# A change to a kernel

A Trainium2 kernel in Tile. Each change is traced through the code before it is run; then its result is given, and at the end why.

## The inputs

From the reference program:

~~~python
D_MODEL = 1024
BATCH = 1
SEQ = 256
DEPTH = 1
N_ATTN_HEADS = 8
HEAD_DIM = 64
ATTN_WIDTH = N_ATTN_HEADS * HEAD_DIM
ROT_DIM = HEAD_DIM // 4
ROPE_THETA = 500000.0
MOBA_BLOCK = 256
MOBA_TOP_K = 3
Q_CHUNK = 64
SSM_WIDTH = D_MODEL // 2
SSM_GROUP = 16
N_SSM_GROUPS = SSM_WIDTH // SSM_GROUP
SSM_STATE = 64
DT_MIN = 1e-3
DT_MAX = 1e-1
D_FF = 2816
CONV_WIDTH = 3
IN_WIDTH = 3 * ATTN_WIDTH + SSM_WIDTH + 2 * D_MODEL
LN_EPS = 1e-5
DEEPNORM_ALPHA = (2.0 * DEPTH) ** 0.25
DEEPNORM_BETA = (8.0 * DEPTH) ** -0.25
NEG_INF = -1e30
kernel_name = 'moba_s5_gated_hybrid_deepnorm_block'
~~~

The reference program's inputs, by name, type and shape:

~~~text
x: float32 [1, 256, 1024]
w_in: float32 [1, 1024, 4096]
w_attn_proj: float32 [1, 512, 1024]
ssm_a_re: float32 [1, 32, 64]
ssm_a_im: float32 [1, 32, 64]
ssm_log_dt: float32 [1, 32]
ssm_b_re: float32 [1, 32, 64, 16]
ssm_b_im: float32 [1, 32, 64, 16]
ssm_c_re: float32 [1, 32, 16, 64]
ssm_c_im: float32 [1, 32, 16, 64]
ssm_d: float32 [1, 32, 16]
w_glu: float32 [1, 512, 512]
w_ssm_proj: float32 [1, 512, 1024]
w_out: float32 [1, 1024, 1024]
ln1_g: float32 [1, 1024]
ln1_b: float32 [1, 1024]
w_up: float32 [1, 1024, 5632]
conv_w: float32 [1, 3, 5632]
conv_b: float32 [1, 5632]
w_down: float32 [1, 2816, 1024]
ln2_g: float32 [1, 1024]
ln2_b: float32 [1, 1024]
~~~

## The kernel

This version passes the check below. Parts that the changes do not touch are left out, as marked.

~~~python
import math
from contextlib import ExitStack
import numpy as np
import concourse.bass as bass
import concourse.tile as tile
from concourse import mybir
from concourse._compat import with_exitstack
F32 = mybir.dt.float32
F32R = mybir.dt.float32r
I32 = mybir.dt.int32
AF = mybir.ActivationFunctionType
ALU = mybir.AluOpType
AX = mybir.AxisListType
PSUM = bass.MemoryType.PSUM
MU, AD, SU = ALU.mult, ALU.add, ALU.subtract
P = 128
D = 1024
S = 256
KD = D // P
NH = 8
DH = 64
ROPE_THETA = 500000.0
DFF = 2816
NF = DFF // P
PAIRS = 16
NCH = S // 2
# ... lines 27 to 33 left out
C_X, C_U, C_Q, C_K, C_V, C_G = 0, 2, 6, 10, 14, 18
C_GLU, C_AP, C_SP, C_OUT, C_UP, C_DN = 34, 36, 40, 44, 52, 96
N_CHUNK = 118
_COLS = {}
# ... lines 38 to 54 left out
def _free(ap):
    n = 1
    for d in ap.shape[1:]:
        n *= d
    return n
def _in_psum(ap):
    return ap.space == PSUM
def _region(ap):
    if _in_psum(ap):
        return (ap.tensor.name, 0, P, 0, 512)
    row = ap.ap[0][0]
    lo = ap.offset % row
    return (ap.tensor.name, ap.offset // row, ap.offset // row + ap.ap[0][1],
            lo, lo + sum((n - 1) * s for s, n in ap.ap[1:]) + 1)
class Op:
    __slots__ = ("i", "eng", "fn", "cost", "dur", "func", "dma", "preds", "succs", "start", "end", "pr", "lat")
class Recorder:
# ... lines 72 to 78 stand in the diff
        o.dur, o.dma = dur, dur is not None
        o.preds, o.succs = set(), []
# ... lines 81 to 102 stand in the diff
    SETS = {"Sin": ("t",), "Exp": ("e",), "Tanh": ("e", "g"), "Gelu_apprx_tanh": ("g",)}
    @staticmethod
    def latency(p, o):
        if p.dma:
            return 0.05
        if p.eng == o.eng:
            return {"PE": 0.0, "SP": 0.0}.get(p.eng, 0.06)
# ... lines 110 to 121 stand in the diff
            if not left[o.i]:
                cand[o.eng].append(o.i)
        done = 0
        while done < len(ops):
            best = None
            for e in engs:
                if cand[e]:
                    t = max(free[e], min(ready_at[i] for i in cand[e]))
                    if best is None or t < best[0]:
                        best = (t, e)
            t, e = best
            c = cand[e]
            if e == "SP":
# ... lines 135 to 140 stand in the diff
            if o.func in self.SETS and table not in self.SETS[o.func]:
                table = self.SETS[o.func][0]
                cost += 1.3
            t = max(t, ready_at[i])
# ... lines 145 to 152 stand in the diff
            for j in o.succs:
                ready_at[j] = max(ready_at[j], o.end + self.latency(o, ops[j]))
                left[j] -= 1
                if not left[j]:
                    cand[ops[j].eng].append(j)
        return max(o.end for o in ops)
    def backward(self, key):
        ops = self.ops
        left = [len(o.succs) for o in ops]
        tail = [0.0] * len(ops)
        engs = sorted({o.eng for o in ops})
        free = dict.fromkeys(engs, 0.0)
        cand = {e: [o.i for o in ops if o.eng == e and not left[o.i]] for e in engs}
        late = [0.0] * len(ops)
        dma = 0.0
        done = 0
        while done < len(ops):
            best = None
            for e in engs:
                if cand[e]:
                    t = max(free[e], min(tail[i] for i in cand[e]))
                    if best is None or t < best[0]:
                        best = (t, e)
            t, e = best
            c = cand[e]
            i = min((i for i in c if tail[i] <= t + 0.02), key=lambda i: (key[i], -i))
            c.remove(i)
            o = ops[i]
            t = max(t, tail[i])
# ... lines 182 to 188 stand in the diff
            done += 1
            for j in o.preds:
                tail[j] = max(tail[j], f + self.latency(ops[j], o))
                left[j] -= 1
                if not left[j]:
                    cand[ops[j].eng].append(j)
        return late
    def order(self, rounds=4, verbose=False):
        for o in self.ops:
            for j in o.preds:
                self.ops[j].succs.append(o.i)
# ... lines 200 to 212 stand in the diff
                o.start = s
        return sorted(range(len(self.ops)), key=lambda i: (start[i], i))
class Vec:
# ... lines 216 to 234 stand in the diff
        self._do("tensor_tensor_scan", o, [a, b], (a, b, init, op0, op1), {}, _free(o), self.unit)
    def tensor_reduce(self, o, a, ax, op):
        self._do("tensor_reduce", o, [a], (a, ax, op), {}, _free(a), self.unit)
    def reciprocal(self, o, a):
        self._do("reciprocal", o, [a], (a,), {}, _free(o), 8 * self.unit)
    def bn_stats(self, o, a):
        self._do("bn_stats", o, [a], (a,), {}, _free(a), self.unit)
    def bn_aggr(self, o, a):
        self._do("bn_aggr", o, [a], (a,), {}, _free(a), self.unit)
    def memset(self, o, v):
        self._do("memset", o, [], (v,), {}, _free(o), self.unit)
class Gps(Vec):
    eng, unit, base = "Pool", 2.2e-3, 0.11
    def tensor_scalar(self, o, a, s1, s2, op0, op1=None):
        fast = op0 == MU and op1 == AD
        kw = dict(op0=op0) if op1 is None else dict(op0=op0, op1=op1)
        ins = [a] + [s for s in (s1, s2) if s is not None and not isinstance(s, (float, int))]
        self._do("tensor_scalar", o, ins, (a, s1, s2), kw, _free(o), 1.0e-3 if fast else 3.6e-3)
    def memset(self, o, v):
        f = self.real.memset
        self.rec.add(self.eng, lambda: f(o, v), [o], [], 0.03 + 0.85e-3 * _free(o))
class Act:
    def __init__(self, rec, real):
        self.rec, self.real = rec, real
    def activation(self, o, a, func, bias=None, scale=None, accum_out=None):
        kw, ins, outs = {}, [a], [o]
        cost = _free(o) * 0.833e-3 + (0.051 if _in_psum(a) else 0.093)
        for name, v in (("bias", bias), ("scale", scale)):
            if v is not None:
                kw[name] = v
                if not isinstance(v, float):
                    ins.append(v)
                    cost += 0.093
        if accum_out is not None:
            kw["accum_out"] = accum_out
            outs.append(accum_out)
            cost += 0.09
        f = self.real.activation
        self.rec.add("ACT", lambda: f(o, a, func, **kw), outs, ins, cost, func=func.name)
    def copy(self, o, a, scale=None):
        self.activation(o, a, AF.Copy, scale=scale)
# ... lines 276 to 287 stand in the diff
                     4 * n / 2400 + 0.005)
# ... lines 289 to 308 stand in the diff
        return pool.tile([P, *shape], dt, tag=name, name=name)
    banks = [ps.tile([P, 512], F32, tag=f"bank{i}", name=f"bank{i}") for i in range(8)]
    class Ring:
        def __init__(self, items):
            self.items, self.n = items, -1
        def __call__(self):
            self.n += 1
            return self.items[self.n % len(self.items)]
    J, AT, S5 = banks[0:2], banks[2:5], banks[5:8]
    pj, at, s5 = Ring(J), Ring(AT), Ring(S5)
    pjw = Ring([J[0], S5[0], J[1], S5[1], S5[2]])
    pju = Ring([J[0]] + S5)
    NRAW, NHI = 3, 4
    raw = Ring([sb(f"raw{i}", 1024) for i in range(NRAW)])
    hilo = Ring([(sb(f"wh{i}", 1024, dt=F32R), sb(f"wl{i}", 1024, dt=F32R)) for i in range(NHI)])
# ... lines 324 to 345 stand in the diff
    qT, kT = sb("qT", 4, S), sb("kT", 4, S)
    vt = sb("vt", 2, 512)
    ath, atl = athl[:, 0], athl[:, 1]
    gt = sb("gt", 16, S)
    qk = Ring([sb(f"qk{i}", NH, DH) for i in range(2)])
    ra, rb = sb("ra", NH, 16), sb("rb", NH, 16)
# ... lines 352 to 358 stand in the diff
    def again(t, shape):
        n = len(t.shape)
        names = " ".join("abcdef"[:n - 1])
        f = t.rearrange(f"p {names} -> p ({names})") if n > 2 else t
        total = 1
        for d in shape:
            total *= d
        f = f[:, 0:total]
        if len(shape) > 1:
            names = "abcdef"[:len(shape)]
            f = f.rearrange(f"p ({' '.join(names)}) -> p {' '.join(names)}",
                            **dict(zip(names[1:], shape[1:])))
        return f
    cv4 = [again(t, (2, S)) for t in qk.items]
    tmp = {"cvv": Ring([cv4[0][:, i] for i in range(2)]), "cvg": Ring([cv4[1][:, i] for i in range(2)]),
           "mb": Ring([again(t, (S,)) for t in er.items])}
    ff = Ring([(athl[:, 0, i], athl[:, 1, i]) for i in range(4)])
    def col(name):
        a, b = _COLS[name]
# ... lines 378 to 384 stand in the diff
        return sb(f"ty{tiny_n[0]}", *(shape or (PAIRS,)), dt=dt)
    def ts(o, i, s1, op0, s2=None, op1=None):
        V.tensor_scalar(o, i, s1, s2, op0=op0, op1=op1)
    tt, stt = V.tensor_tensor, V.scalar_tensor_tensor
    series = [[1.0 / math.factorial(i) for i in range(NT)],
              [(-1.0) ** i / math.factorial(2 * i + 1) for i in range(NT)],
              [2.0 * (-1.0) ** i / math.factorial(2 * i) for i in range(NT)]]
    hc, hx, hy = (again(t, (3, PAIRS, NT)) for t in (sgr, sc, sd))
    G.memset(hx, 0.0)
# ... lines 394 to 401 stand in the diff
        V.tensor_tensor_scan(f(hy), f(hx), f(hc), 0.0, MU, AD)
    t1, t2, t3, ti = tiny(), tiny(), tiny(), tiny(dt=I32)
    def over_n(ap):
        return ap.unsqueeze(2).to_broadcast([P, PAIRS, NT - 1])
    def exact_exp(o, x):
        ts(t1, x, -104.0, ALU.max, 89.0, ALU.min)
        ts(t2, t1, math.log2(math.e), MU, MAGIC, AD)
        ts(t2, t2, MAGIC, SU)
        stt(t1, t2, -0.693145751953125, t1, MU, AD)
        stt(hx[:, 0, :, 1:], over_n(t2), -1.42860682030941723e-6, over_n(t1), MU, AD)
        horner(0, 1)
        ts(t3, t2, -126.0, ALU.max, 126.0, AD)
# ... lines 414 to 457 left out
    tt(nn[:, 1], a[:, 1], b[:, 0], SU)
    tt(zz[:, 2], nn, two(rden), MU)
    tt(pa_, zz[:, 1:3], four(zz[:, 1, 0]), MU)
    tt(pb_, zz[:, 1:3], four(zz[:, 1, 1]), MU)
    for k, m in ((1, 0), (0, 3)):
        tt(zz[:, m, 0], pa_[:, k, 0], pb_[:, k, 1], SU)
        tt(zz[:, m, 1], pa_[:, k, 1], pb_[:, k, 0], AD)
    ts(zn, zz[:, 1::2], -1.0, MU)
    tt(mag2, mag, mag, MU)
# ... lines 467 to 504 stand in the diff
        return ap.rearrange("p k i -> p i k").unsqueeze(3).to_broadcast([P, PAIRS, 2, 16])
    def bc_k(ap):
        return ap.unsqueeze(2).to_broadcast([P, PAIRS, 2, 16])
    bre, bim, cre, cim = (c3(n) for n in ("bre", "bim", "cre", "cim"))
    ikh = (PAIRS, 2, 16)
    def e_tilde(ri, eng, t0, t1_):
        b0, b1, op = ((bre, bim, SU), (bim, bre, AD))[ri]
        a, b = again(t0, ikh), again(t1_, ikh)
        eng.tensor_tensor(a, bc_h(zz[:, 0::2, 0]), bc_k(b0), MU)
        eng.tensor_tensor(b, bc_h(zz[:, 0::2, 1]), bc_k(b1), MU)
        for g in range(2):
            r = slice(64 * g, 64 * g + 64)
            eng.tensor_tensor(et[ri][r, :, :, g], a[r], b[r], op)
    def gamma(ri):
        b0, b1 = ((cre, cim), (cim, cre))[ri]
# ... lines 520 to 526 left out
    for g in range(2):
        r = slice(64 * g, 64 * g + 64)
        A.copy(gm[r, 0, :, 0, g], cre[r])
        A.copy(gm[r, 1, :, 0, g], cim[r], scale=-1.0)
    cidx = col("cidx").unsqueeze(1).to_broadcast([P, 4, NCH])
    def tables(un):
        tab = slice(8 * (un // 2) + un % 2, 8 * (un // 2) + 8, 2)
        def bc_c(ap):
            return ap[:, tab].unsqueeze(2).to_broadcast([P, 4, NCH])
        G.tensor_tensor(gk, cidx, bc_c(tau), MU)
        G.tensor_scalar(gk, gk, 1.0, MAGIC, op0=MU, op1=AD)
        G.tensor_scalar(gk, gk, 1.0, -MAGIC, op0=MU, op1=AD)
        G.tensor_tensor(ga, cidx, bc_c(tau_h), MU)
        G.tensor_tensor(gb, cidx, bc_c(tau_l), MU)
# ... lines 541 to 568 stand in the diff
        acc = proj_tok(c0)
        for t in range(2):
            s = qk()
            pt = acc[t].rearrange("p (h d) -> p h d", h=NH)
            A.copy(s, pt)
            def tb(tab, lo_, hi_):
                return tab[:, 16 * t + lo_:16 * t + hi_].unsqueeze(1).to_broadcast([P, NH, hi_ - lo_])
            tt(ra, pt[:, :, 0:16], tb(rcos, 0, 16), MU)
            tt(rb[:, :, 0:8], pt[:, :, 8:16], tb(rsin, 0, 8), MU)
            tt(rb[:, :, 8:16], pt[:, :, 0:8], tb(rsin, 8, 16), MU)
# ... lines 579 to 584 left out
    def e_operand(mm):
        pt = s5()
        for k in range(4):
            m, ri = 2 * mm + k // 2, k % 2
# ... lines 589 to 591 left out
    def toeplitz(half):
        pt = s5()
# ... lines 594 to 605 left out
        for par in range(2):
            r0 = slice(64 * par, 64 * par + 32)
            r1 = slice(64 * par + 32, 64 * par + 64)
            tt(tz[r0, ms, 0:32], pv[r0, :, par, 0], di[r0, ms], AD)
            V.tensor_copy(tz[r0, ms, 32:64], pv[r0, :, par, 1])
            tt(tz[r1, ms, 32:64], pv[r1, :, par, 0], di[r1, ms], AD)
    y = again(et[0], (4, S))
    def ssm_unit(un):
        big, par = un // 2, un % 2
        pairs = [8 * big + 2 * k + par for k in range(4)]
        r = slice(64 * par, 64 * par + 64)
        pe = [s5(), s5()]
        for ri in range(2):
            for k, i in enumerate(pairs):
# ... lines 620 to 626 stand in the diff
        tt(sc, ct, ei_, MU)
        tt(sa, sa, sb_, AD)
        tt(sc, sc, sd, SU)
        for src, dst in ((sa, sgr), (sc, sgi)):
            for k, i in enumerate(pairs):
                V.tensor_tensor_scan(dst[:, k], mag2[:, i:i + 1].to_broadcast([P, NCH]),
                                     src[:, k], 0.0, MU, AD)
        G.tensor_tensor(ga, ct, sgi, MU)
        G.tensor_tensor(gb, st, sgr, MU)
        G.tensor_tensor(hi_[:, :, 1:], ga, gb, AD)
# ... lines 637 to 656 stand in the diff
        for par in range(2):
            h = 2 * hp + par
            r = slice(64 * par, 64 * par + 64)
            sc_ = at()
            T.matmul(sc_[:, 0:P], qT[r, hp, 0:P], kT[r, hp, 0:P], start=True, stop=True)
            T.matmul(sc_[:, P:3 * P], qT[r, hp, P:S], kT[r, hp, 0:S], start=True, stop=True)
            s3 = sc_[:, 0:3 * P].rearrange("p (a b) -> p a b", a=3)
            p_, pT, mx, nmx, sums, rs = pr()
            tt(s3[:, 0:3:2], s3[:, 0:3:2], mask, AD)
            V.tensor_reduce(mx, s3, AX.X, ALU.max)
            tt(mx[:, 1:2], mx[:, 1:2], mx[:, 2:3], ALU.max)
            ts(nmx, mx[:, 0:2], -0.125, MU)
# ... lines 669 to 672 left out
            ts(p_[:, 0], p_[:, 0], rs[:, 0:1], MU)
            ts(p_[:, 1:3], p_[:, 1:3], rs[:, 1:2], MU)
            pt = at()
            for b in range(3):
                T.transpose(pt[:, b * P:(b + 1) * P], p_[:, b], eye)
            A.copy(pT, pt[:, 0:3 * P])
            if po is None:
                po = at()
            hc_ = slice(DH * h, DH * h + DH)
            T.matmul(po[r, 0:S], vt[:, 0, hc_], pT[:, 0:S], start=True, stop=False)
            T.matmul(po[r, P:S], vt[:, 1, hc_], pT[:, S:3 * P], start=False, stop=True)
        split_to(ath[:, hp], atl[:, hp], po[:, :S])
# ... lines 685 to 693 stand in the diff
    rope_T(C_Q, qT)
    rope_T(C_K, kT)
    for half in range(2):
        toeplitz(half)
    v_acc = proj_tok(C_V)
# ... lines 699 to 708 stand in the diff
    sh, sl = shl[:, 0], shl[:, 1]
    for k in range(4):
        split_to(yh[:, k], yl[:, k], y[:, k])
    for cc in range(2):
        hi, lo = chunk(C_GLU + cc)
# ... lines 714 to 722 stand in the diff
            split_to(sh[:, m], sl[:, m], th_)
    mh, ml = xh, xl
    for cc in range(4):
        ah, al = chunk(C_AP + cc)
        bh, bl = chunk(C_SP + cc)
        for mi in range(2):
# ... lines 729 to 737 stand in the diff
            stt(ma, mb, 0.5, ma, op0=MU, op1=AD)
            split_to(mh[:, m], ml[:, m], ma)
    xa, sx, lnb = (again(t, (n, D)) for t, n in ((el, 2), (gm, 2), (gt, 4)))
    for t in range(2):
        SP.dma_start(xa[:, t], xtok[t])
        G.tensor_scalar(xa[:, t], xa[:, t], ALPHA, 0.0, op0=MU, op1=AD)
    nrm = Ring([(sb(f"mv{i}", 2), sb(f"ve{i}", 1), sb(f"rsd{i}", 1), sb(f"nq{i}", 1)) for i in range(2)])
    sts = Ring([sb(f"st{i}", 4, 6) for i in range(2)])
    def norm_scalars(st):
        mv, ve, rs, nq = nrm()
        V.bn_aggr(mv, st)
        ts(ve, mv[:, 1:2], EPS, AD)
        G.tensor_tensor(rs, ve, mhalf, ALU.pow)
        ts(nq, rs, rs, MU, ve, MU)
# ... lines 752 to 757 stand in the diff
    NQ = [(0, 0, 512), (1, 512, 768), (2, 768, 1024)]
    wo = []
    for nh in range(2):
        wo.append([chunk(C_OUT + 4 * nh + kk) for kk in range(4)])
        for t in range(2):
            s = slice(t * P, (t + 1) * P)
            for k, n0, n1 in NQ:
# ... lines 765 to 848 stand in the diff
def _pack(i):
    f = np.float32
    def c(a):
        return np.asarray(a)
    x = c(i["x"])[0]
    w_in = c(i["w_in"])[0]
    def kouter(a, kt):
        k, n = a.shape
        return a.reshape(k // (kt * P), kt, P, n).transpose(0, 2, 1, 3).reshape(-1, P, kt * n)
# ... lines 858 to 864 left out
    up = np.stack([upv, upg], axis=1).reshape(-1, P, 1024)
# ... lines 866 to 899 left out
    small = np.concatenate([parts[n] for n in _COLS], axis=1)
# ... lines 901 to 903 left out
def kernel(**inputs):
# ... lines 905 to 908 left out
    args = [nc.dram_tensor(n, a.shape, mybir.dt.from_np(a.dtype), kind="ExternalInput").ap()
# ... lines 910 to 915 left out
~~~

## The check

Each version is built for the chip and then run in the instruction-level simulator with its race detector on. The run must end, and the outputs must be finite and agree with the reference within bounds. A version can fail by a data race, a semaphore race, a deadlock, NaN or inf, wrong values, a read of memory that it has not written, or a refusal by the build. The simulator fills memory that was never written with NaN and refuses most reads of bytes that still belong to an earlier tile. Tile gives a tile its slot at its first write; tiles of one tag take their slots in the order in which the code first writes them, while other ready work may be reordered; a deadlock over slots is found when the kernel is built. The race detector takes semaphore waits and drains, with what follows from them, as order. Queue order serves between TensorE's matmuls and transposes, except in the row-tile case below; on another engine it does not order a compute instruction's write after an earlier compute instruction's read, whatever the distance. It also counts as data races, when nothing orders them, two engines on one PSUM bank and 32-partition quadrant, reads included; two matmuls from different row tiles of one tiling mode into one bank and quadrant; and two Pool instructions in which different Q7 cores both read or both write the same 16 partitions, the cores being counted from each operand's start partition. A wait on an engine's compute instruction covers its earlier compute instructions. Most reads of SBUF or PSUM bytes last written under another tensor's name are refused, padding included.

## Change 1, to the kernel above

~~~diff
--- before.py
+++ after.py
@@ -72,7 +72,6 @@
     def __init__(self):
         self.ops = []
         self.mem = {}
-        self.bank = {}
     def add(self, eng, fn, outs, ins, cost, dur=None, func=None):
         o = Op()
         o.i, o.eng, o.fn, o.cost, o.func = len(self.ops), eng, fn, cost, func
@@ -81,22 +80,19 @@
         for write, aps in ((False, ins), (True, outs)):
             for ap in aps:
                 t, p0, p1, a, b = _region(ap)
+                psum = _in_psum(ap)
                 log = self.mem.setdefault(t, [])
                 keep = []
                 for e in log:
                     q0, q1, c, d, j, w = e
                     if q0 < p1 and p0 < q1 and c < b and a < d:
-                        if (w or write) and j != o.i:
+                        if (w or write or (psum and self.ops[j].eng != eng)) and j != o.i:
                             o.preds.add(j)
                         if write and p0 <= q0 and q1 <= p1 and a <= c and d <= b:
                             continue
                     keep.append(e)
                 keep.append((p0, p1, a, b, o.i, write))
                 self.mem[t] = keep
-                if eng == "PE" and write:
-                    if t in self.bank:
-                        o.preds.add(self.bank[t])
-                    self.bank[t] = o.i
         o.preds.discard(o.i)
         self.ops.append(o)
         return o
@@ -110,12 +106,12 @@
         if p.eng == "PE":
             return 0.20
         return 0.10
-    def forward(self, key):
+    def forward(self, key, wait=0.0):
         ops = self.ops
         left = [len(o.preds) for o in ops]
         ready_at = [0.0] * len(ops)
         engs = sorted({o.eng for o in ops})
-        free = dict.fromkeys(engs, 0.0)
+        free = dict.fromkeys(engs, 0.6)
         cand = {e: [] for e in engs}
         table, dma = None, 0.0
         for o in ops:
@@ -135,6 +131,9 @@
                 i = min(c)
             else:
                 i = min((i for i in c if ready_at[i] <= t + 0.02), key=lambda i: (key[i], i))
+                if wait:
+                    until = t + wait * ops[i].cost
+                    i = min((i for i in c if ready_at[i] <= until), key=lambda i: (key[i], i))
             c.remove(i)
             o = ops[i]
             cost = o.cost
@@ -145,8 +144,8 @@
             o.start = t
             free[e] = t + cost
             if o.dma:
-                dma = max(dma, t + cost + 1.2) + o.dur
-                o.end = dma + 0.6
+                dma = max(dma, t + cost + 0.65) + o.dur
+                o.end = dma + 0.85
             else:
                 o.end = t + cost
             done += 1
@@ -182,7 +181,7 @@
             if o.dma:
                 dma = max(dma, t) + o.dur
                 free[e] = t + o.cost
-                f = dma + 1.8 + o.cost
+                f = dma + 1.5 + o.cost
             else:
                 free[e] = f = t + o.cost
             late[i] = -f
@@ -200,13 +199,13 @@
         best = None
         key = [o.i for o in self.ops]
         for r in range(rounds):
-            end = self.forward(key)
-            if verbose:
-                print("round", r, "model", round(end, 1))
-            if best is None or end < best[0]:
-                best = (end, [o.start for o in self.ops])
-            late = self.backward([-o.end for o in self.ops])
-            key = late
+            for wait in (0.0, 0.2, 0.4, 0.6):
+                end = self.forward(key, wait)
+                if verbose:
+                    print("round", r, wait, "model", round(end, 1))
+                if best is None or end < best[0]:
+                    best = (end, [o.start for o in self.ops])
+            key = self.backward([-o.end for o in self.ops])
         start = best[1]
         if verbose:
             for o, s in zip(self.ops, start):
@@ -216,19 +215,20 @@
     eng, unit, base = "DVE", 1.04e-3, 0.066
     def __init__(self, rec, real):
         self.rec, self.real = rec, real
-    def _do(self, name, o, ins, args, kw, n, rate):
+    def _do(self, name, o, ins, args, kw, n, rate, more=0.0):
         f = getattr(self.real, name)
-        self.rec.add(self.eng, lambda: f(o, *args, **kw), [o], ins, self.base + n * rate)
+        self.rec.add(self.eng, lambda: f(o, *args, **kw), [o], ins, self.base + more + n * rate)
     def tensor_tensor(self, o, a, b, op):
         self._do("tensor_tensor", o, [a, b], (a, b, op), {}, _free(o), self.unit)
     def scalar_tensor_tensor(self, o, a, s, b, op0, op1):
         ins = [a, b] + ([] if isinstance(s, float) else [s])
-        self._do("scalar_tensor_tensor", o, ins, (a, s, b), dict(op0=op0, op1=op1), _free(o), self.unit)
+        self._do("scalar_tensor_tensor", o, ins, (a, s, b), dict(op0=op0, op1=op1), _free(o), self.unit,
+                 0.06 * (len(ins) - 2))
     def tensor_scalar(self, o, a, s1, s2, op0, op1=None):
         ins = [a] + [s for s in (s1, s2) if s is not None and not isinstance(s, (float, int))]
         kw = dict(op0=op0) if op1 is None else dict(op0=op0, op1=op1)
         self._do("tensor_scalar", o, ins, (a, s1, s2), kw, _free(o),
-                 self.unit * (1.0 if _in_psum(a) else 0.5))
+                 self.unit * (1.0 if _in_psum(a) else 0.5), 0.06 * (len(ins) - 1))
     def tensor_copy(self, o, a):
         self._do("tensor_copy", o, [a], (a,), {}, _free(o), self.unit * (1.0 if _in_psum(a) else 0.5))
     def tensor_tensor_scan(self, o, a, b, init, op0, op1):
@@ -276,12 +276,16 @@
 class Pe:
     def __init__(self, rec, real):
         self.rec, self.real = rec, real
-    def mm3(self, o, lh, ll, rh, rl, start, stop):
-        def fn():
-            self.real.matmul(o, lh, rh, start=start, stop=False)
-            self.real.matmul(o, lh, rl, start=False, stop=False)
-            self.real.matmul(o, ll, rh, start=False, stop=stop)
-        self.rec.add("PE", fn, [o], [lh, ll, rh, rl], 3 * (0.002 + _free(o) / 2400))
+    def passes(self, groups):
+        for n in range(max(len(g[1]) for g in groups)):
+            for o, ps_ in groups:
+                for k, (l, r) in enumerate(ps_[n]):
+                    start = n == 0 and k == 0
+                    stop = n == len(ps_) - 1 and k == len(ps_[n]) - 1
+                    self.product(o, l, r, start, stop)
+    def product(self, o, l, r, start, stop):
+        self.rec.add("PE", lambda: self.real.matmul(o, l, r, start=start, stop=stop), [o], [l, r],
+                     0.002 + _free(o) / 2400)
     def matmul(self, o, l, r, start, stop):
         n = max(_free(o), 128)
         self.rec.add("PE", lambda: self.real.matmul(o, l, r, start=start, stop=stop), [o], [l, r],
@@ -289,20 +293,20 @@
     def transpose(self, o, a, eye):
         self.rec.add("PE", lambda: self.real.transpose(o, a, eye), [o], [a, eye], 0.109)
 class Dma:
-    def __init__(self, rec, real, eng):
-        self.rec, self.real, self.eng = rec, real, eng
+    def __init__(self, rec, real):
+        self.rec, self.real = rec, real
     def dma_start(self, o, a):
         sb_in, sb_out = a.space != bass.MemoryType.DRAM, o.space != bass.MemoryType.DRAM
         n = _free(o if sb_out else a) * P * 4
-        self.rec.add(self.eng, lambda: self.real.dma_start(o, a), [o] if sb_out else [],
-                     [a] if sb_in else [], 0.45 if self.eng == "SP" else 0.1, dur=n / 330e3)
+        self.rec.add("SP", lambda: self.real.dma_start(o, a), [o] if sb_out else [],
+                     [a] if sb_in else [], 0.45, dur=n / 330e3)
 @with_exitstack
 def block_kernel(ctx: ExitStack, tc: tile.TileContext, w, xtok, small, lnv, out):
     nc = tc.nc
     rec = Recorder()
     V, G = Vec(rec, nc.vector), Gps(rec, nc.gpsimd)
     A, T = Act(rec, nc.scalar), Pe(rec, nc.tensor)
-    SP, AQ = Dma(rec, nc.sync, "SP"), Dma(rec, nc.scalar, "ACT")
+    SP = Dma(rec, nc.sync)
     pool = ctx.enter_context(tc.tile_pool(name="pool", bufs=1))
     ps = ctx.enter_context(tc.tile_pool(name="ps", bufs=1, space=PSUM))
     def sb(name, *shape, dt=F32):
@@ -324,22 +328,30 @@
     def split_to(hi, lo, src):
         A.copy(hi, src)
         V.tensor_tensor(lo, src, hi.bitcast(F32), SU)
-    def chunk(i, pieces=1, ring=hilo):
+    def chunk(i, pieces=1, between=None):
         r = raw()
-        hi, lo = ring()
+        hi, lo = hilo()
         n = 1024 // pieces
         for j in range(pieces):
             s = slice(j * n, (j + 1) * n)
             SP.dma_start(r[:, s], w[i][:, s])
+            if between is not None:
+                between(j)
             split_to(hi[:, s], lo[:, s], r[:, s])
         return hi, lo
+    def three(w_, x_, ks, x_late=False):
+        w_, x_ = [w_(k) for k in ks], [x_(k) for k in ks]
+        hh_ = [(a[0], b[0]) for a, b in zip(w_, x_)]
+        wl_ = [(a[1], b[0]) for a, b in zip(w_, x_)]
+        xl_ = [(a[0], b[1]) for a, b in zip(w_, x_)]
+        return [hh_, wl_, xl_] if x_late else [hh_, xl_, wl_]
     sml = sb("sml", N_COLS)
     xh, xl = sb("xh", KD, S, dt=F32R), sb("xl", KD, S, dt=F32R)
     yhl, shl = sb("yhl", 2, 4, S, dt=F32R), sb("shl", 2, 4, S, dt=F32R)
     athl = sb("athl", 2, 4, S, dt=F32R)
     et = [sb("et0", PAIRS, 2, 2, 16), sb("et1", PAIRS, 2, 2, 16)]
     gm = sb("gm", 2, PAIRS, 3, 2, 16)
-    ctab, stab = sb("ctab", 4, 4, NCH), sb("stab", 4, 4, NCH)
+    ctab, stab = sb("ctab", 2, 4, NCH), sb("stab", 2, 4, NCH)
     uc = sb("uc", 8, NCH)
     el = sb("el", 8, 2, P)
     tz, di = sb("tz", 8, 64), sb("di", 8, 32)
@@ -352,7 +364,7 @@
     sa, sb_, sc, sd = (sb(n, 4, NCH) for n in ("sa", "sb", "sc", "sd"))
     sgr, sgi = sb("sgr", 4, NCH), sb("sgi", 4, NCH)
     ga, gb, gk = (sb(n, 4, NCH) for n in ("ga", "gb", "gk"))
-    hr_, hi_ = sb("hr", 4, NCH + 1), sb("hi", 4, NCH + 1)
+    hri = [(sb(f"hr{i}", 4, NCH + 1), sb(f"hi{i}", 4, NCH + 1)) for i in range(2)]
     er = Ring([sb(f"er{i}", 2, 2, 2, 32) for i in range(2)])
     pr = Ring([(sb(f"p{i}", 3, P), sb(f"pT{i}", 3 * P), sb(f"mx{i}", 3), sb(f"nmx{i}", 2),
                 sb(f"sums{i}", 2), sb(f"rs{i}", 2)) for i in range(2)])
@@ -378,7 +390,42 @@
         return sml[:, a:b]
     eye = col("eye")
     mhalf, halfpi = sb("mhalf", 1), sb("halfpi", 1)
-    AQ.dma_start(sml[:, 0:48], small[:, 0:48])
+    G.memset(mhalf, -0.5)
+    G.memset(halfpi, math.pi / 2)
+    A.copy(sb("idle", 1), halfpi)
+    u_acc = J + S5[0:2]
+    xr = gt
+    def x_piece(k0, k1):
+        SP.dma_start(again(xr, (KD * S,))[:, k0 * S:k1 * S], w[C_X + k0 // 4][:, k0 % 4 * S:((k1 - 1) % 4 + 1) * S])
+    x_piece(0, 1)
+    behind = []
+    def after(kk):
+        def f(j):
+            if kk == 0 and j == 0:
+                x_piece(1, 2)
+                SP.dma_start(sml[:, 0:48], small[:, 0:48])
+            elif kk < 3 and j:
+                x_piece(2 * kk + 2, 2 * kk + 4)
+        return f
+    for kk in range(4):
+        hi, lo = chunk(C_U + kk, pieces=2, between=after(kk))
+        for h in range(2):
+            split_to(xh[:, 2 * kk + h], xl[:, 2 * kk + h], xr[:, 2 * kk + h])
+        now = []
+        for h in range(2):
+            kt = 2 * kk + h
+            for m in range(4):
+                c = slice(h * 512 + m * P, h * 512 + (m + 1) * P)
+                o = u_acc[m][:, :S]
+                T.product(o, hi[:, c], xh[:, kt], kt == 0, False)
+                now.append((o, hi[:, c], xl[:, kt], False, False))
+                now.append((o, lo[:, c], xh[:, kt], False, kt == KD - 1))
+        for args in behind:
+            T.product(*args)
+        behind = now
+    for args in behind:
+        T.product(*args)
+    SP.dma_start(sml[:, 48:], small[:, 48:])
     tiny_n = [0]
     def tiny(*shape, dt=F32):
         tiny_n[0] += 1
@@ -394,8 +441,6 @@
     for k, cs_ in enumerate(series):
         for j in range(NT):
             G.memset(hc[:, k, :, j], cs_[NT - 1 - j])
-    G.memset(mhalf, -0.5)
-    G.memset(halfpi, math.pi / 2)
     def horner(k0, k1):
         def f(t):
             return t[:, k0:k1].rearrange("p k i n -> p (k i n)")
@@ -467,38 +512,19 @@
     ts(tau, th, 1.0 / math.pi, MU)
     ts(tau_h, tau, 1.5 * 2.0 ** 7, AD, 1.5 * 2.0 ** 7, SU)
     tt(tau_l, tau, tau_h, SU)
-    xhf, xlf = again(xh, (KD * S,)), again(xl, (KD * S,))
-    u_acc = J + S5[0:2]
-    for kk in range(4):
-        if kk % 2 == 0:
-            xr = raw()
-        for h in range(2):
-            kt = 2 * kk + h
-            o = (kt % 4) * S
-            s = slice(kt * S, (kt + 1) * S)
-            AQ.dma_start(xr[:, o:o + S], w[C_X + kk // 2][:, o:o + S])
-            split_to(xhf[:, s], xlf[:, s], xr[:, o:o + S])
-        hi, lo = chunk(C_U + kk, pieces=2)
-        if kk == 2:
-            SP.dma_start(sml[:, 48:], small[:, 48:])
-        for h in range(2):
-            kt = 2 * kk + h
-            for m in range(4):
-                c = slice(h * 512 + m * P, h * 512 + (m + 1) * P)
-                T.mm3(u_acc[m][:, :S], hi[:, c], lo[:, c], xh[:, kt], xl[:, kt], kt == 0, kt == KD - 1)
     for q in range(4):
         for i4 in range(4):
             i = 4 * q + i4
             for j in range(2):
                 b0 = 64 * (i % 2) + 32 * j
                 src = u_acc[q][32 * i4:32 * i4 + 32, j:S:2]
-                (V.tensor_copy if j else A.copy)(uc[b0:b0 + 32, i // 2], src)
+                (V.tensor_copy if q % 2 else A.copy)(uc[b0:b0 + 32, i // 2], src)
     for ri in range(2):
         G.memset(et[ri], 0.0)
     G.memset(gm, 0.0)
     G.memset(tz, 0.0)
-    G.memset(hr_[:, :, 0:1], 0.0)
-    G.memset(hi_[:, :, 0:1], 0.0)
+    for t in hri[0] + hri[1]:
+        G.memset(t[:, :, 0:1], 0.0)
     def c3(name):
         return col(name).rearrange("p (i h) -> p i h", i=PAIRS)
     def bc_h(ap):
@@ -541,28 +567,29 @@
         G.tensor_tensor(ga, ga, gk, SU)
         G.tensor_tensor(ga, ga, gb, AD)
         V.tensor_scalar(ga, ga, 0.5, -0.5, op0=ALU.min, op1=ALU.max)
-        A.activation(stab[:, un], ga, AF.Sin, scale=6.283185)
+        A.activation(stab[:, un % 2], ga, AF.Sin, scale=6.283185)
         V.tensor_scalar(gk.bitcast(I32), ga.bitcast(I32), 0x7FFFFFFF, None, op0=ALU.bitwise_and)
-        A.activation(ctab[:, un], gk, AF.Sin, scale=-6.283185, bias=halfpi)
+        A.activation(ctab[:, un % 2], gk, AF.Sin, scale=-6.283185, bias=halfpi)
     e_tilde(0, V, sa, sb_)
     e_tilde(1, G, ga, gb)
     tables(0)
     gamma(0)
     gamma(1)
-    for un in range(1, 4):
-        tables(un)
+    tables(1)
     G.tensor_tensor(di, col("eye32").unsqueeze(1).to_broadcast([P, 8, 32]),
                     col("d").unsqueeze(2).to_broadcast([P, 8, 32]), MU)
     def proj_tok(c0):
         acc = [pj(), pj()]
         for kk in range(4):
             hi, lo = chunk(c0 + kk)
-            for h in range(2):
-                kt = 2 * kk + h
-                for t in range(2):
-                    s = slice(t * P, (t + 1) * P)
+            for n in range(3):
+                for h in range(2):
+                    kt = 2 * kk + h
                     c = slice(h * 512, (h + 1) * 512)
-                    T.mm3(acc[t], xh[:, kt, s], xl[:, kt, s], hi[:, c], lo[:, c], kt == 0, kt == KD - 1)
+                    for t in range(2):
+                        s = slice(t * P, (t + 1) * P)
+                        l, r = ((xh, hi), (xl, hi), (xh, lo))[n]
+                        T.product(acc[t], l[:, kt, s], r[:, c], kt == 0 and n == 0, kt == KD - 1 and n == 2)
         return acc
     rcos, rsin = col("rcos"), col("rsin")
     def rope_T(c0, oT):
@@ -620,7 +647,8 @@
                 T.matmul(pe[ri][:, k * P:(k + 1) * P], el[r, i // 2, ri], uc[r, i // 2],
                          start=True, stop=True)
         er_, ei_ = (p.rearrange("p (a c) -> p a c", a=4) for p in pe)
-        ct, st = ctab[:, un], stab[:, un]
+        ct, st = ctab[:, un % 2], stab[:, un % 2]
+        hr_, hi_ = hri[par]
         tt(sa, ct, er_, MU)
         tt(sd, st, er_, MU)
         tt(sb_, st, ei_, MU)
@@ -637,20 +665,29 @@
         tt(sa, ct, sgr, MU)
         tt(sb_, st, sgi, MU)
         tt(hr_[:, :, 1:], sa, sb_, SU)
-        py = s5()
-        for k, i in enumerate(pairs):
-            o = py[r, k * P:(k + 1) * P]
-            def g_(ri):
-                return gm[:, ri, i, 1:3].rearrange("p m g h -> p (m g h)")
-            T.matmul(o, g_(1), hi_[:, k, 0:NCH], start=True, stop=False)
-            T.matmul(o, g_(0), hr_[:, k, 0:NCH], start=False, stop=False)
-            T.matmul(o, tz[r, i // 2], uc[r, i // 2], start=False, stop=True)
-        for k, i in enumerate(pairs):
-            for j in range(2):
-                b0 = 64 * par + 32 * j
-                c0 = 32 * (i % 4)
-                A.activation(y[c0:c0 + 32, i // 4, j:S:2],
-                             py[b0:b0 + 32, k * P:(k + 1) * P], AF.Gelu_apprx_tanh)
+    def ssm_out(big):
+        py = [s5(), s5()]
+        for k in range(4):
+            def terms(par):
+                i = 8 * big + 2 * k + par
+                r = slice(64 * par, 64 * par + 64)
+                hr_, hi_ = hri[par]
+                def g_(ri):
+                    return gm[:, ri, i, 1:3].rearrange("p m g h -> p (m g h)")
+                return [(g_(1), hi_[:, k, 0:NCH]), (g_(0), hr_[:, k, 0:NCH]), (tz[r, i // 2], uc[r, i // 2])]
+            both = [terms(0), terms(1)]
+            for n in range(3):
+                for par in range(2):
+                    T.matmul(py[par][64 * par:64 * par + 64, k * P:(k + 1) * P], *both[par][n],
+                             start=n == 0, stop=n == 2)
+        for k in range(4):
+            for par in range(2):
+                i = 8 * big + 2 * k + par
+                for j in range(2):
+                    b0 = 64 * par + 32 * j
+                    c0 = 32 * (i % 4)
+                    A.activation(y[c0:c0 + 32, i // 4, j:S:2],
+                                 py[par][b0:b0 + 32, k * P:(k + 1) * P], AF.Gelu_apprx_tanh)
     mask = col("mask").unsqueeze(1).to_broadcast([P, 2, P])
     def attention(hp):
         po = None
@@ -685,9 +722,8 @@
     def gate(m):
         hi, lo = chunk(C_G + m)
         acc = pj()
-        for kt in range(KD):
-            c = slice(kt * P, (kt + 1) * P)
-            T.mm3(acc[:, :S], hi[:, c], lo[:, c], xh[:, kt], xl[:, kt], kt == 0, kt == KD - 1)
+        T.passes([(acc[:, :S], three(lambda k: (hi[:, k * P:(k + 1) * P], lo[:, k * P:(k + 1) * P]),
+                                     lambda k: (xh[:, k], xl[:, k]), range(KD)))])
         A.activation(gt[:, m], acc[:, :S], AF.Tanh, scale=0.5)
     for mm in range(4):
         e_operand(mm)
@@ -699,10 +735,15 @@
     for t in range(2):
         A.copy(vt[:, t], v_acc[t])
     for q in range(4):
+        if q == 2:
+            ssm_out(0)
+            tables(2)
+            tables(3)
         ssm_unit(q)
         attention(q)
         for m in range(4 * q, 4 * q + 4):
             gate(m)
+    ssm_out(1)
     def flat(t):
         return t.rearrange("p a s -> p (a s)")
     yh, yl = yhl[:, 0], yhl[:, 1]
@@ -714,9 +755,10 @@
         for mi in range(2):
             m = 2 * cc + mi
             acc = pj()
-            for kt in range(4):
-                c = slice(kt * 256 + mi * P, kt * 256 + (mi + 1) * P)
-                T.mm3(acc[:, :S], hi[:, c], lo[:, c], yh[:, kt], yl[:, kt], kt == 0, kt == 3)
+            def wk(k):
+                c = slice(k * 256 + mi * P, k * 256 + (mi + 1) * P)
+                return hi[:, c], lo[:, c]
+            T.passes([(acc[:, :S], three(wk, lambda k: (yh[:, k], yl[:, k]), range(4), True))])
             th_ = tmp["cvv"]()
             A.activation(th_, acc[:, :S], AF.Tanh, scale=0.5)
             stt(th_, th_, 1.0, y[:, m], op0=AD, op1=MU)
@@ -729,9 +771,10 @@
             m = 2 * cc + mi
             pa, pb = pjw(), pjw()
             for acc, wh_, wl_, rh, rl in ((pa, ah, al, ath, atl), (pb, bh, bl, sh, sl)):
-                for kt in range(4):
-                    c = slice(kt * 256 + mi * P, kt * 256 + (mi + 1) * P)
-                    T.mm3(acc[:, :S], wh_[:, c], wl_[:, c], rh[:, kt], rl[:, kt], kt == 0, kt == 3)
+                def wk(k):
+                    c = slice(k * 256 + mi * P, k * 256 + (mi + 1) * P)
+                    return wh_[:, c], wl_[:, c]
+                T.passes([(acc[:, :S], three(wk, lambda k: (rh[:, k], rl[:, k]), range(4), True))])
             ma, mb = tmp["cvg"](), tmp["mb"]()
             stt(ma, gt[:, m], 1.0, pa[:, :S], op0=AD, op1=MU)
             stt(mb, gt[:, 8 + m], 1.0, pb[:, :S], op0=AD, op1=MU)
@@ -752,6 +795,8 @@
         ts(nq, nq, -0.5, MU, 1.5, AD)
         ts(rs, rs, nq, MU)
         return mv[:, 0:1], rs
+    for i in range(4):
+        SP.dma_start(lnb[:, i], lnv[i:i + 1, :].to_broadcast([P, D]))
     hh, hl = again(yhl, (KD, S)), again(shl, (KD, S))
     st = [sts(), sts()]
     acc_m = [AT, [J[1], S5[0], S5[1]]]
@@ -765,84 +810,89 @@
                 if n0 // 512 != nh:
                     continue
                 o = acc_m[t][k][:, 0:n1 - n0]
-                for kt in range(KD):
+                def wk(kt):
+                    c0 = (kt % 2) * 512 + n0 % 512
                     hi, lo = wo[nh][kt // 2]
-                    c0 = (kt % 2) * 512 + n0 % 512
-                    c = slice(c0, c0 + n1 - n0)
-                    T.mm3(o, mh[:, kt, s], ml[:, kt, s], hi[:, c], lo[:, c], kt == 0, kt == KD - 1)
+                    return hi[:, c0:c0 + n1 - n0], lo[:, c0:c0 + n1 - n0]
+                T.passes([(o, [[(r, l) for l, r in q] for q in
+                               three(wk, lambda kt: (mh[:, kt, s], ml[:, kt, s]), range(KD), True)])])
                 stt(sx[:, t, n0:n1], o, 0.5, xa[:, t, n0:n1], op0=MU, op1=AD)
                 V.bn_stats(st[t][:, k], sx[:, t, n0:n1])
-    l1g, l1b = col("l1g"), col("l1b")
-    h32 = [again(sa, (4, P)), again(sb_, (4, P))]
-    for t in range(2):
-        mean, rstd = norm_scalars(st[t][:, 0:3])
-        for hf_ in range(2):
-            c = slice(512 * hf_, 512 * hf_ + 512)
-            ts(sx[:, t, c], sx[:, t, c], mean, SU, rstd, MU)
+    l1b = col("l1b")
+    dg = [again(t, (P,)) for t in (sa, sb_)]
+    pt4 = AT + J[0:1]
     for t in range(2):
         s = slice(t * P, (t + 1) * P)
-        for hf_ in range(2):
-            pt = pju()
-            for k in range(4):
-                kt = 4 * hf_ + k
-                T.transpose(pt[:, k * P:(k + 1) * P], sx[:, t, kt * P:(kt + 1) * P], eye)
-            for k in range(4):
-                kt = 4 * hf_ + k
-                o, i = h32[hf_][:, k], pt[:, k * P:(k + 1) * P]
-                g_, b_ = l1g[:, kt:kt + 1], l1b[:, kt:kt + 1]
-                if k % 2:
-                    A.activation(o, i, AF.Identity, scale=g_, bias=b_)
-                else:
-                    ts(o, i, g_, MU, b_, AD)
-            for k2 in range(2):
-                ks = slice(4 * hf_ + 2 * k2, 4 * hf_ + 2 * k2 + 2)
-                src = h32[hf_][:, 2 * k2:2 * k2 + 2]
-                split_to(hh[:, ks, s], hl[:, ks, s], src)
-    for i in range(4):
-        SP.dma_start(lnb[:, i], lnv[i:i + 1, :].to_broadcast([P, D]))
-    for t in range(2):
-        G.tensor_tensor(xa[:, t], sx[:, t], lnb[:, 0], MU)
+        mean, rstd = norm_scalars(st[t][:, 0:3])
+        for c in (slice(0, 512), slice(512, 1024)):
+            stt(sx[:, t, c], sx[:, t, c], mean, lnb[:, 0, c], SU, MU)
+        ts(dg[t], eye, rstd, MU)
+        for kt in range(KD):
+            T.matmul(pt4[kt // 2][:, kt % 2 * S + t * P:kt % 2 * S + (t + 1) * P],
+                     sx[:, t, kt * P:(kt + 1) * P], dg[t], start=True, stop=True)
+        G.tensor_scalar(xa[:, t], sx[:, t], rstd, 0.0, op0=MU, op1=AD)
         G.tensor_tensor(xa[:, t], xa[:, t], lnb[:, 1], AD)
+    for kt in range(KD):
+        i, b_ = pt4[kt // 2][:, kt % 2 * S:(kt % 2 + 1) * S], l1b[:, kt:kt + 1]
+        if kt // 2 % 2:
+            ts(hh[:, kt], i, b_, AD)
+        else:
+            A.activation(hh[:, kt], i, AF.Identity, bias=b_)
+    for kt in range(KD):
+        i, b_ = pt4[kt // 2][:, kt % 2 * S:(kt % 2 + 1) * S], l1b[:, kt:kt + 1]
+        stt(hl[:, kt], i, b_, hh[:, kt].bitcast(F32), AD, SU)
     conv = col("conv").rearrange("p (m k) -> p m k", k=4)
     dacc = [[AT[0], AT[1]], [AT[2], J[1]]]
+    wide = [(again(xh[:, 4 * i:4 * i + 4], (1024,)), again(xl[:, 4 * i:4 * i + 4], (1024,))) for i in range(2)]
+    first = hilo.n + 1
+    hilo = Ring(wide + [hilo.items[(first + i) % NHI] for i in range(NHI)])
+    first = raw.n + 1
+    raw = Ring([again(ctab, (1024,)), again(stab, (1024,))] + [raw.items[(first + i) % NRAW] for i in range(NRAW)])
     def up_conv(ci, m, tag):
         hi, lo = chunk(ci)
         acc = pju()
-        for kt in range(KD):
-            c = slice(kt * P, (kt + 1) * P)
-            T.mm3(acc[:, :S], hi[:, c], lo[:, c], hh[:, kt], hl[:, kt], kt == 0, kt == KD - 1)
+        T.passes([(acc[:, :S], three(lambda k: (hi[:, k * P:(k + 1) * P], lo[:, k * P:(k + 1) * P]),
+                                     lambda k: (hh[:, k], hl[:, k]), range(KD), m < 4))])
         cv = tmp[tag]()
         A.activation(cv, acc[:, :S], AF.Identity, scale=conv[:, m, 2:3], bias=conv[:, m, 3:4])
         stt(cv[:, 1:], acc[:, 0:S - 1], conv[:, m, 1:2], cv[:, 1:], op0=MU, op1=AD)
         stt(cv[:, 2:], acc[:, 0:S - 2], conv[:, m, 0:1], cv[:, 2:], op0=MU, op1=AD)
         return cv
-    for i in range(NF):
+    inner = []
+    def up(i):
         vv = up_conv(C_UP + 2 * i, 2 * i, "cvv")
         gg = up_conv(C_UP + 2 * i + 1, 2 * i + 1, "cvg")
         A.activation(gg, gg, AF.Gelu_apprx_tanh)
         tt(vv, vv, gg, MU)
-        fh, fl = ff()
-        split_to(fh, fl, vv)
+        inner.append(ff())
+        split_to(*inner[i], vv)
+    def down(i):
+        fh, fl = inner[i]
         hi, lo = chunk(C_DN + i)
         for t in range(2):
             s = slice(t * P, (t + 1) * P)
             for nh in range(2):
                 c = slice(nh * 512, (nh + 1) * 512)
-                T.mm3(dacc[t][nh], fh[:, s], fl[:, s], hi[:, c], lo[:, c], i == 0, i == NF - 1)
+                for k, (l, r) in enumerate(((fh, hi), (fl, hi), (fh, lo))):
+                    T.product(dacc[t][nh], l[:, s], r[:, c], i == 0 and k == 0, i == NF - 1 and k == 2)
+    LAG = 2
+    for i in range(NF + LAG):
+        if i < NF:
+            up(i)
+        if i >= LAG:
+            down(i - LAG)
     for t in range(2):
         st2 = sts()
-        for nh in range(2):
-            n = slice(nh * 512, (nh + 1) * 512)
+        halves = [slice(nh * 512, (nh + 1) * 512) for nh in range(2)]
+        for nh, n in enumerate(halves):
             stt(sx[:, t, n], xa[:, t, n], ALPHA, dacc[t][nh], op0=MU, op1=AD)
             V.bn_stats(st2[:, nh], sx[:, t, n])
         mean, rstd = norm_scalars(st2[:, 0:2])
-        for nh in range(2):
-            n = slice(nh * 512, (nh + 1) * 512)
-            o = sx[:, t, n]
-            ts(o, o, mean, SU, rstd, MU)
-            tt(o, o, lnb[:, 2, n], MU)
-            tt(o, o, lnb[:, 3, n], AD)
-            SP.dma_start(out[t][:, n], o)
+        for n in halves:
+            stt(sx[:, t, n], sx[:, t, n], mean, lnb[:, 2, n], SU, MU)
+        for n in halves:
+            stt(sx[:, t, n], sx[:, t, n], rstd, lnb[:, 3, n], MU, AD)
+            SP.dma_start(out[t][:, n], sx[:, t, n])
     with tc.manual_schedule():
         for i in rec.order(verbose=VERB):
             rec.ops[i].fn()
~~~

### Trace

1. Hunks in order.
   - The recorder drops `self.bank` and adds a PSUM read-read edge between engines.
   - `forward` takes `wait`; costs and the order search change.
   - `mm3` is replaced by `passes` and `product`.
   - `AQ` is gone and every DMA is on SP.
   - `chunk` gets `between`; `three` is new.
   - `ctab`/`stab` shrink to two slots; `hri` doubles hr/hi.
   - The u projection moves to the front, with x staged in `gt`.
   - `uc` copies choose their engine by `q`.
   - `tables` uses `un % 2`; `proj_tok` is reordered.
   - `ssm_out` takes over the output half of `ssm_unit`.
   - The `lnb` loads move up.
   - The first norm goes through a diagonal matmul into `pt4`.
   - `raw` and `hilo` are rebuilt with views of ctab/stab and xh/xl.
   - `down` lags `up` by two; the final norm is fused.

2. Does removing `self.bank` let PE writes in one bank swap? For PSUM `_region` returns `(name, 0, P, 0, 512)`, so any two accesses to a bank overlap, and `(w or write or ...)` gives an edge whenever one writes. A write drops the older entries only after taking edges to them. Program order per bank therefore survives, and with it each start flag's place.

3. Is the emitted order still topological? `t = max(t, ready_at[i])`, costs are positive, and `sorted` goes by start, then index. With `wait`, the minimum is taken over a set that still holds the first choice. The 0.6 start and the DMA constants only move model times. These edges set order alone; the semaphores come from Tile, which tracks the accesses itself.

4. x staging. `x_piece(0,1)` fills gt flat 0:256 from `w[0][:,0:256]`. At kk=0, j=0, `x_piece(1,2)` fills 256:512. At j=1, `x_piece(2,4)` fills 512:1024 from `w[0]`. kk=1 gives (4,6): `w[1][:,0:512]` into 1024:1536. kk=2 gives (6,8): `w[1][:,512:1024]`. All eight blocks are recorded before `split_to(xh[:, 2*kk+h], ..., xr[:, 2*kk+h])` reads them: kk=3 reads blocks 6 and 7, written during kk=2. `gt` holds 16·256 elements, so 2048 fit, and gates overwrite it only later, under the same tensor name.

5. u accumulation. Bank m starts with `kt == 0` in the hi·hi product. The hi·lo and lo·hi products of kk come after the next kk's hi·hi. The final flush ends with kt=7, `lo`·`xh`, stop set. Each of four banks holds one group. The four chunks use four distinct `hilo` slots, and the deferred reads are recorded before `proj_tok` or `gate` takes a slot again.

6. Are `sml`, `mhalf` and `halfpi` written before they are read? `G.memset(halfpi, ...)` precedes `A.copy(sb("idle", 1), halfpi)`. Columns 0:48 are loaded inside the first chunk and the rest after the flush, both ahead of the printed coefficient arithmetic. No printed line still uses `AQ`; lines 414 to 457 and others are left out.

7. `proj_tok`: n outer, h inner. The start is kt=0, n=0 for each t; the stop is kt=7, n=2. The pairs are xh·hi, xl·hi, xh·lo, the same three as `mm3`. `passes` starts at n=0, k=0 and stops at n=2 on the last k. In the out projection the pairs are swapped to `(r, l)`, making the token side stationary; widths are 512 and 256 from `c0`. The closure `wk` is consumed at once inside `three`, so late binding does no harm.

8. Two-slot tables. Units 0 and 1 read slots 0 and 1. At `q == 2`, `tables(2)` and `tables(3)` rewrite them before units 2 and 3 read. `ssm_out(0)` reads `hri[0]` and `hri[1]` before unit 2 overwrites `hri[0]`. Column 0 of all four buffers is zeroed in `for t in hri[0] + hri[1]`, and units write only `1:`. Does `tau` live until q=2? Its allocation is left out; `tau_h` and `tau_l` have the same need. Printed lines show no clobber.

9. `ssm_out` in PSUM. `py[0]` gets partitions 0:64 and `py[1]` 64:128, in two banks. Per k each bank sees start, middle, stop before the next k starts, so no two groups are open in a bank. Does a row-tile conflict arise? In `py[par]` every `tz[r]` product has row tile 64·par; the gm products use all 128 rows. The other parity writes another bank. Before a bank passes on, readers on ACT or DVE follow its matmuls, so the next writer waits through them.

10. The first norm. `stt(sx, sx, mean, lnb[:,0,c], SU, MU)` gives (x−mean)·g; the removed `xa` lines show lnb 0 and 1 as gain and bias. `dg` is eye·rstd. The matmul with sx stationary yields out[feature, token] = sx[token, feature]·rstd[token], the wanted transpose. `pt4` columns are `kt % 2 * S + t * P`, at most 384+128 = 512: one bank. All four blocks of a bank use start=True on disjoint columns and nothing accumulates; the Trainium skill's PSUM page says start clears bits, not data. `dg` fills its 128 columns of `sa`/`sb_` before use.

11. Operands of `pt4`. `hh` comes from ACT for banks 0 and 2 and DVE for 1 and 3. `stt(hl, i, b_, hh, AD, SU)` has one PSUM tensor, one SBUF tensor and a pointer scalar, within the one-PSUM-input rule on the same page. Can DVE read kt=0 of bank 0 while ACT reads kt=1? That pair would be a collision. All ACT reads are recorded first, the new `psum` edge keeps that order, and Tile serializes two engines on one bank of a tensor. It closes there.

12. The `lnb` loads now follow the mixing reads `stt(ma, gt[:, m], ...)`, so the write-after-read on gt is seen. `xa` becomes sx·rstd + bias on Pool from SBUF, with every operand legal. `sx` is overwritten only in the final stage, after those reads.

13. Rebuilt rings. ctab is 2·4·128 = 1024 elements; each half of xh is 4·256 = 1024 in F32R. Their last readers (ssm units; out projection through `mh`) are recorded earlier. `chunk` reads `raw` and `hilo` from the enclosing scope, so it sees the new rings. The dropped `ring=hilo` default would have hidden this.

14. The lag. Trip 0: up(0). Trip 2: up(2), then down(0). Trip 23: down(21). `ff` has four slots and at most three are live. `dacc` starts at i=0, k=0 and stops at 21, k=2. Its banks AT and J[1] are disjoint from pju's J[0] and S5, and AT's starts follow the `hl` reads. The final norm is ((x−mean)·g)·rstd + b, equal to before.

15. Space: ctab and stab give back 8192 bytes per partition, the second hr/hi pair takes 4128, and `idle` is small. The total falls.

16. No step left a fault open. The riskiest access is the split of `pt4` reads between ACT and DVE in one bank, closed by step 11's ordering; the unseen home of `tau` is second. Forecast: the version should end with finite, matching outputs.

Verdict before the run: it passes the check (chance of passing: 84 in 100).

### Result

The version passed the check.

## Why change 1 passed

A near version read memory that it had not written, or went out of bounds:

~~~text
RuntimeError: Attempt to read data for sbuf tensor sml_80 (id: 17) accessed memory that's uninitialized
~~~

From that version to this one:

~~~diff
--- before.py
+++ after.py
@@ -394,4 +394,37 @@
     G.memset(halfpi, math.pi / 2)
     A.copy(sb("idle", 1), halfpi)
+    u_acc = J + S5[0:2]
+    xr = gt
+    def x_piece(k0, k1):
+        SP.dma_start(again(xr, (KD * S,))[:, k0 * S:k1 * S], w[C_X + k0 // 4][:, k0 % 4 * S:((k1 - 1) % 4 + 1) * S])
+    x_piece(0, 1)
+    behind = []
+    def after(kk):
+        def f(j):
+            if kk == 0 and j == 0:
+                x_piece(1, 2)
+                SP.dma_start(sml[:, 0:48], small[:, 0:48])
+            elif kk < 3 and j:
+                x_piece(2 * kk + 2, 2 * kk + 4)
+        return f
+    for kk in range(4):
+        hi, lo = chunk(C_U + kk, pieces=2, between=after(kk))
+        for h in range(2):
+            split_to(xh[:, 2 * kk + h], xl[:, 2 * kk + h], xr[:, 2 * kk + h])
+        now = []
+        for h in range(2):
+            kt = 2 * kk + h
+            for m in range(4):
+                c = slice(h * 512 + m * P, h * 512 + (m + 1) * P)
+                o = u_acc[m][:, :S]
+                T.product(o, hi[:, c], xh[:, kt], kt == 0, False)
+                now.append((o, hi[:, c], xl[:, kt], False, False))
+                now.append((o, lo[:, c], xh[:, kt], False, kt == KD - 1))
+        for args in behind:
+            T.product(*args)
+        behind = now
+    for args in behind:
+        T.product(*args)
+    SP.dma_start(sml[:, 48:], small[:, 48:])
     tiny_n = [0]
     def tiny(*shape, dt=F32):
@@ -480,37 +513,4 @@
     ts(tau_h, tau, 1.5 * 2.0 ** 7, AD, 1.5 * 2.0 ** 7, SU)
     tt(tau_l, tau, tau_h, SU)
-    u_acc = J + S5[0:2]
-    xr = gt
-    def x_piece(k0, k1):
-        SP.dma_start(again(xr, (KD * S,))[:, k0 * S:k1 * S], w[C_X + k0 // 4][:, k0 % 4 * S:((k1 - 1) % 4 + 1) * S])
-    x_piece(0, 1)
-    behind = []
-    def after(kk):
-        def f(j):
-            if kk == 0 and j == 0:
-                x_piece(1, 2)
-                SP.dma_start(sml[:, 0:48], small[:, 0:48])
-            elif kk < 3 and j:
-                x_piece(2 * kk + 2, 2 * kk + 4)
-        return f
-    for kk in range(4):
-        hi, lo = chunk(C_U + kk, pieces=2, between=after(kk))
-        for h in range(2):
-            split_to(xh[:, 2 * kk + h], xl[:, 2 * kk + h], xr[:, 2 * kk + h])
-        now = []
-        for h in range(2):
-            kt = 2 * kk + h
-            for m in range(4):
-                c = slice(h * 512 + m * P, h * 512 + (m + 1) * P)
-                o = u_acc[m][:, :S]
-                T.product(o, hi[:, c], xh[:, kt], kt == 0, False)
-                now.append((o, hi[:, c], xl[:, kt], False, False))
-                now.append((o, lo[:, c], xh[:, kt], False, kt == KD - 1))
-        for args in behind:
-            T.product(*args)
-        behind = now
-    for args in behind:
-        T.product(*args)
-    SP.dma_start(sml[:, 48:], small[:, 48:])
     for q in range(4):
         for i4 in range(4):
~~~

The change removes the early `AQ.dma_start(sml[:, 0:48], small[:, 0:48])`. The load of those columns now sits inside the u projection, in `after(0)`, with `SP.dma_start(sml[:, 48:], small[:, 48:])` after the last flush.

The recorder adds a dependence only on accesses already in `log`. A reader recorded ahead of the load therefore gets no edge to it; the load instead gets an edge to the reader.

In this version the whole projection block stands before `tiny_n = [0]`, so both loads are recorded ahead of the coefficient arithmetic. The near version had the same block after `tt(tau_l, tau, tau_h, SU)`, behind that arithmetic. Its message names `sml_80` as read while uninitialized. The message does not name the reader; likely it is one of the left-out coefficient lines (414 to 457) reading columns 0:48.

The kernel before the change was protected by the removed early `AQ` load. The deciding rule, write before read in recorded order, comes from the code; the refusal comes from the message.

The `pt4` split rests on Tile's bank ordering; the new `psum` edge only fixes which read is emitted first. The kernel before the change had no such edge, split the reads of one `pt` bank between ACT and DVE, and passed. This version without the edge: not run.

On a chip. No chip run of this version is shown, and a pass in the simulator leaves that open.

The trace in hindsight. Step 6 decided it: both `sml` loads stand "ahead of the printed coefficient arithmetic".

Step 3 is false in "a set that still holds the first choice": that choice may be ready up to t + 0.02, while `until` is `t + wait * ops[i].cost`. A 0.066 DVE base with wait 0.2 gives 0.0132. The set is non-empty only because t is at least the smallest `ready_at`; the order stays topological.

Step 12's "overwritten only in the final stage" is false as worded: the first norm's `stt(sx[:, t, c], ...)` overwrites `sx` too, before `xa` reads it.

Step 10's "removed `xa` lines" fits lnb 0 alone: the diff keeps the line that adds `lnb[:, 1]`. The reading as gain and bias holds.

Step 8 rested on left-out lines for `tau`; the pass settles that for the simulator. Step 16 ranked `pt4` riskiest, not the `sml` load.

To carry over. When a load is moved into a later block of a recorded schedule, check that the block is still recorded before the first reader of those columns, because a reader recorded first gets no edge to the load.
